# Rescheduling the second hidden half, its transposes and its Winograd sums across the FFN seam, with the product-3 sum and its store semaphores moved to another buffer

A Trainium2 kernel in raw Bass, reviewed for correctness before it was run.

## The reference

~~~python
import jax, jax.numpy as jnp
from jax import lax
import numpy as np
D_MODEL = 2048
BATCH = 1
SEQ = 512
DEPTH = 1
HEAD_DIM = 64
ATTN_HEADS = 16
ATTN_KV_HEADS = 4
ATTN_GROUP = ATTN_HEADS // ATTN_KV_HEADS
ATTN_WIDTH = ATTN_HEADS * HEAD_DIM
KV_WIDTH = ATTN_KV_HEADS * HEAD_DIM
WINDOW = 128
BLOCK = 128
RWKV_HEADS = 16
RWKV_HEAD_SIZE = 64
RWKV_WIDTH = RWKV_HEADS * RWKV_HEAD_SIZE
DECAY_RANK = 64
ICLR_RANK = 64
VRES_RANK = 32
GATE_RANK = 160
SHIFT_WIDTH = 3 * RWKV_WIDTH + DECAY_RANK + ICLR_RANK + GATE_RANK
FFN_HIDDEN = -(-8 * D_MODEL // (3 * 256)) * 256
IN_SPLITS = (ATTN_WIDTH, KV_WIDTH, KV_WIDTH, SHIFT_WIDTH, D_MODEL, D_MODEL)
N_IN = sum(IN_SPLITS)
NORM_EPS = 1e-5
LNX_EPS = 64e-5
kernel_name = 'hybrid_swa_sink_alibi_rwkv7_gated_swiglu'
def split_last(t, sizes):
    idx = np.cumsum(np.array(sizes))[:-1].tolist()
    return jnp.split(t, idx, axis=-1)
def rms_norm(x, g):
    x32 = x.astype(jnp.float32)
    y = x32 * lax.rsqrt(jnp.mean(x32 * x32, axis=-1, keepdims=True) + NORM_EPS)
    return (y * g.astype(jnp.float32)).astype(x.dtype)
def token_shift_mix(p, mu):
    prev = jnp.pad(p, ((0, 0), (1, 0), (0, 0)))[:, :-1]
    return p + (prev - p) * mu
def alibi_slopes():
    return jnp.exp2(-8.0 * jnp.arange(1, ATTN_HEADS + 1, dtype=jnp.float32) / ATTN_HEADS)
def sliding_window_attention(q, k, v, sinks):
    B, T, _ = q.shape
    nb = T // BLOCK
    qb = q.reshape(B, nb, BLOCK, ATTN_KV_HEADS, ATTN_GROUP, HEAD_DIM)
    kb = k.reshape(B, nb, BLOCK, ATTN_KV_HEADS, HEAD_DIM)
    vb = v.reshape(B, nb, BLOCK, ATTN_KV_HEADS, HEAD_DIM)
    def with_prev(t):
        prev = jnp.concatenate([jnp.zeros_like(t[:, :1]), t[:, :-1]], axis=1)
        return jnp.concatenate([prev, t], axis=2)
    kw, vw = with_prev(kb), with_prev(vb)
    s = jnp.einsum('bnqkgd,bnskd->bnkgqs', qb, kw).astype(jnp.float32) * (HEAD_DIM ** -0.5)
    qi = jnp.arange(BLOCK)[:, None]
    kj = jnp.arange(2 * BLOCK)[None, :]
    dist = BLOCK + qi - kj
    kpos = (jnp.arange(nb)[:, None] - 1) * BLOCK + jnp.arange(2 * BLOCK)[None, :]
    valid = ((dist >= 0) & (dist < WINDOW))[None] & (kpos >= 0)[:, None, :]
    slopes = alibi_slopes().reshape(ATTN_KV_HEADS, ATTN_GROUP)
    s = s - slopes[:, :, None, None] * dist.astype(jnp.float32)
    s = jnp.where(valid[None, :, None, None], s, -jnp.inf)
    sink = jnp.broadcast_to(sinks.astype(jnp.float32).reshape(ATTN_KV_HEADS, ATTN_GROUP, 1, 1),
                            s.shape[:-1] + (1,))
    p = jax.nn.softmax(jnp.concatenate([s, sink], axis=-1), axis=-1)[..., :-1]
    o = jnp.einsum('bnkgqs,bnskd->bnqkgd', p.astype(v.dtype), vw)
    return o.reshape(B, T, ATTN_WIDTH)
def rwkv7_time_mix(r, k, v, dw, da, dg, decay_up, decay_bias, iclr_up, iclr_bias, gate_up,
                   k_k, k_a, r_k, lnx_w, lnx_b):
    B, T, C = r.shape
    H, N = RWKV_HEADS, RWKV_HEAD_SIZE
    f32 = jnp.float32
    w_log = -jax.nn.softplus(-(decay_bias + jnp.tanh(dw) @ decay_up).astype(f32)) - 0.5
    decay = jnp.exp(-jnp.exp(w_log))
    a = jax.nn.sigmoid((iclr_bias + da @ iclr_up).astype(f32))
    g = jax.nn.sigmoid(dg) @ gate_up
    kk = (k * k_k).astype(f32).reshape(B, T, H, N)
    kk = kk / jnp.maximum(jnp.sqrt(jnp.sum(kk * kk, axis=-1, keepdims=True)), 1e-12)
    k_mod = k.astype(f32) * (1.0 + (a - 1.0) * k_a.astype(f32))
    def heads_tm(t):
        return t.astype(f32).reshape(B, T, H, N).transpose(1, 0, 2, 3)
    def step(S, inp):
        r_t, w_t, k_t, v_t, kk_t, a_t = inp
        sa = jnp.einsum('bhij,bhj->bhi', S, -kk_t)
        S = (S * w_t[:, :, None, :] + sa[..., None] * (kk_t * a_t)[:, :, None, :]
             + v_t[..., None] * k_t[:, :, None, :])
        return S, jnp.einsum('bhij,bhj->bhi', S, r_t)
    S0 = jnp.zeros((B, H, N, N), f32)
    _, y = lax.scan(step, S0, (heads_tm(r), heads_tm(decay), heads_tm(k_mod), heads_tm(v),
                               kk.transpose(1, 0, 2, 3), heads_tm(a)))
    y = y.transpose(1, 0, 2, 3)
    mean = jnp.mean(y, axis=-1, keepdims=True)
    var = jnp.mean(jnp.square(y - mean), axis=-1, keepdims=True)
    y = ((y - mean) * lax.rsqrt(var + LNX_EPS)).reshape(B, T, C)
    y = y * lnx_w.astype(f32) + lnx_b.astype(f32)
    r4 = r.astype(f32).reshape(B, T, H, N)
    bonus = jnp.sum(r4 * k_mod.reshape(B, T, H, N) * r_k.astype(f32), axis=-1, keepdims=True)
    y = y + (bonus * v.astype(f32).reshape(B, T, H, N)).reshape(B, T, C)
    return y.astype(r.dtype) * g
def setup_inputs(seed: int = 0) -> dict:
    key = jax.random.key(seed)
    ks = jax.random.split(key, 32)
    L, D, C = DEPTH, D_MODEL, RWKV_WIDTH
    def nrm(k, shape, scale):
        return jax.random.normal(k, shape, jnp.float32) * scale
    def uni(k, shape, lo, hi):
        return jax.random.uniform(k, shape, jnp.float32, lo, hi)
    return {
        'x': nrm(ks[0], (BATCH, SEQ, D), 1.0),
        'norm_mix': 1.0 + nrm(ks[1], (L, D), 0.02),
        'norm_ffn': 1.0 + nrm(ks[2], (L, D), 0.02),
        'norm_final': 1.0 + nrm(ks[3], (D,), 0.02),
        'w_in': nrm(ks[4], (L, D, N_IN), D ** -0.5),
        'attn_sinks': nrm(ks[5], (L, ATTN_HEADS), 0.5),
        'tshift_mix': uni(ks[6], (L, SHIFT_WIDTH), 0.0, 1.0),
        'decay_up': nrm(ks[7], (L, DECAY_RANK, C), 0.1 * DECAY_RANK ** -0.5),
        'decay_bias': uni(ks[8], (L, C), -5.0, 1.0),
        'iclr_up': nrm(ks[9], (L, ICLR_RANK, C), 0.1 * ICLR_RANK ** -0.5),
        'iclr_bias': nrm(ks[10], (L, C), 0.1),
        'gate_up': nrm(ks[11], (L, GATE_RANK, C), GATE_RANK ** -0.5),
        'k_k': 0.85 + nrm(ks[12], (L, C), 0.05),
        'k_a': 1.0 + nrm(ks[13], (L, C), 0.05),
        'r_k': nrm(ks[14], (L, RWKV_HEADS, RWKV_HEAD_SIZE), 0.1),
        'lnx_w': 1.0 + nrm(ks[15], (L, C), 0.02),
        'lnx_b': nrm(ks[16], (L, C), 0.02),
        'vres_down': nrm(ks[17], (L - 1, D, VRES_RANK), D ** -0.5),
        'vres_mix': uni(ks[18], (L - 1, VRES_RANK), 0.0, 1.0),
        'vres_up': nrm(ks[19], (L - 1, VRES_RANK, C), VRES_RANK ** -0.5),
        'vres_bias': 1.0 + nrm(ks[20], (L - 1, C), 0.1),
        'w_branch_attn': nrm(ks[21], (L, ATTN_WIDTH, D), ATTN_WIDTH ** -0.5),
        'w_branch_rwkv': nrm(ks[22], (L, C, D), C ** -0.5),
        'w_out': nrm(ks[23], (L, D, D), D ** -0.5),
        'ffn_gate': nrm(ks[24], (L, D, FFN_HIDDEN), D ** -0.5),
        'ffn_up': nrm(ks[25], (L, D, FFN_HIDDEN), D ** -0.5),
        'ffn_down': nrm(ks[26], (L, FFN_HIDDEN, D), FFN_HIDDEN ** -0.5),
    }
def reference(x, norm_mix, norm_ffn, norm_final, w_in, attn_sinks, tshift_mix, decay_up,
              decay_bias, iclr_up, iclr_bias, gate_up, k_k, k_a, r_k, lnx_w, lnx_b,
              vres_down, vres_mix, vres_up, vres_bias, w_branch_attn, w_branch_rwkv, w_out,
              ffn_gate, ffn_up, ffn_down):
    v_first = None
    for l in range(DEPTH):
        h = rms_norm(x, norm_mix[l])
        p = h @ w_in[l]
        q, k_att, v_att, rw, gate_a, gate_b = split_last(p, IN_SPLITS)
        rw = token_shift_mix(rw, tshift_mix[l])
        r, k, v, dw, da, dg = split_last(
            rw, (RWKV_WIDTH, RWKV_WIDTH, RWKV_WIDTH, DECAY_RANK, ICLR_RANK, GATE_RANK))
        if l == 0:
            v_first = v
        else:
            dv = token_shift_mix(h @ vres_down[l - 1], vres_mix[l - 1])
            v = v + (v_first - v) * jax.nn.sigmoid(vres_bias[l - 1] + dv @ vres_up[l - 1])
        y_attn = sliding_window_attention(q, k_att, v_att, attn_sinks[l])
        y_rwkv = rwkv7_time_mix(r, k, v, dw, da, dg, decay_up[l], decay_bias[l], iclr_up[l],
                                iclr_bias[l], gate_up[l], k_k[l], k_a[l], r_k[l],
                                lnx_w[l], lnx_b[l])
        merged = (jax.nn.sigmoid(gate_a) * (y_attn @ w_branch_attn[l])
                  + jax.nn.sigmoid(gate_b) * (y_rwkv @ w_branch_rwkv[l]))
        x = x + merged @ w_out[l]
        h = rms_norm(x, norm_ffn[l])
        x = x + (jax.nn.silu(h @ ffn_gate[l]) * (h @ ffn_up[l])) @ ffn_down[l]
    return rms_norm(x, norm_final)
_drawn_inputs = setup_inputs
def setup_inputs(seed=0):
    import zlib
    import numpy as np
    out = dict(_drawn_inputs(seed))
    spreads = {}
    factors = {'norm_mix': 4.288,
     'norm_ffn': 13.488,
     'norm_final': 25.405,
     'attn_sinks': 154.244,
     'decay_up': 22.786,
     'iclr_up': 4.41,
     'iclr_bias': 4.307,
     'k_k': 45.403,
     'k_a': 3.442,
     'lnx_w': 64.0,
     'lnx_b': 64.0}
    for name, (base, spread) in spreads.items():
        noise = np.random.default_rng([zlib.crc32(name.encode()), seed]).standard_normal(out[name].shape)
        drawn = base * np.exp(spread * noise) if base else spread * noise
        out[name] = __import__('jax').numpy.asarray(drawn.astype(out[name].dtype))
    for name, factor in factors.items():
        out[name] = (out[name] * factor).astype(out[name].dtype)
    return out
~~~

## The kernel before

This version passed the check below.

Parts that the change does not touch are left out, as marked.

~~~python
import math
from contextlib import ExitStack
import numpy as np
import concourse.bass as bass
from concourse import mybir
P = 128
D_MODEL, T_SEQ = 2048, 512
KD = D_MODEL // P
HEADS, HD = 16, 64
KV_HEADS = 4
GROUP = HEADS // KV_HEADS
WIDTH = HEADS * HD
KV_WIDTH = KV_HEADS * HD
PAIRS = WIDTH // P
BLOCK = 128
OPERAND_ALIGN = 1024
NB = T_SEQ // BLOCK
CHUNK = 64
LEVELS = 5
BASE = 8
BASE_LEVELS = 2
SOLVE_LEVELS = LEVELS - BASE_LEVELS
assert BASE == 2 << BASE_LEVELS
HALF = P // 2
LAMBDA = math.exp(-0.5)
DECAY_RANK, ICLR_RANK, GATE_RANK = 64, 64, 160
FFN_HIDDEN = -(-8 * D_MODEL // (3 * 256)) * 256
GROUPS_F = 4
FG = FFN_HIDDEN // P // GROUPS_F
NORM_EPS, LNX_EPS = 1e-5, 64e-5
POOL_TILES = (8, 6)
OUT_PARTS = (((0, 4), (8, 12), (12, 16), (4, 8)), ((6, 8), (8, 12), (12, 14), (14, 16)))
POOL_PARTS = ((0, 4), (4, 6))
SLOT = KD * P
DSLOT = FG * P
QUARTER = SLOT // 4
LOW_PIECES = 4
STAGES = KV_HEADS // 2
ATT_TILES = 2 + GROUP
LOW0 = STAGES * ATT_TILES
N_LOW = 3
RW0 = LOW0 + N_LOW
RW_TILES = 7
# ... lines 44 to 46 left out
CHUNK_F = 512
CHUNKS = FFN_HIDDEN // CHUNK_F
CT = CHUNK_F // P
HK = KD // 2
HALF_T = T_SEQ // 2
RING = 4
PRODUCTS = (1, 7, 5, 6, 2, 3, 4)
EARLY, LATE = (1, 7, 6), (5, 2, 3, 4)
assert CHUNKS * CHUNK_F == FFN_HIDDEN and 2 * HK == KD
GROUP_PAIRS = (8, 8, 6)
PASSES = 2 * len(GROUP_PAIRS)
STEPS = CHUNKS + PASSES
LAST = STEPS - 1
assert sum(GROUP_PAIRS) * 2 * P == FFN_HIDDEN
S_PAIR = 16 * 2 * 4
S_ROWS = {1: 0, 2: 1, 5: 2, 7: 3, 6: 4, 4: 5, 3: 6}
SPLIT_ORDER = (1, 7, 5, 6, 4, 2, 3)
TURNED = ((0, 22), (0, 12), (0, 11), (0, 21), (1, 22), (1, 11), (1, 12), (1, 21))
C_MUK, C_MUR, C_MUV, C_DB, C_IB, C_KK, C_KA, C_RK, C_LW, C_LB = range(10)
NCST = 10
UNITS = 2 * NB
SPLIT_ROW = PAIRS + PAIRS // 2
ATT_FILL = ({"first": 8, "scores": 4, "probs0": 4, "probs1": 4, "out": 10},
            {"first": 8, "scores": 2, "probs0": 2, "probs1": 2, "out": 4})
FILL_TILE0 = (ATT_TILES, LOW0, RW0)
for _g in range(STAGES):
    assert (NB * (sum(ATT_FILL[_g].values()) - ATT_FILL[_g]["first"]) + ATT_FILL[_g]["first"]
            == (FILL_TILE0[_g + 1] - FILL_TILE0[_g]) * KD)
FILL = {"prep": 4, "tok": 3, "gram": 2, "solve": 3, "base": 7, "level_a": 2, "level_b": 1, "join_a": 2, "join_b": 2,
# ... lines 76 to 94 left out
PARTS = ("u2", "u3", "c22", "c12", "hid1", "c21", "hid2", "t2", "t1", "sa", "sb")
DOWN_PARTS = ("u2", "u3", "c22", "c12", "c21")
LAST_PARTS = ("p7", "p5", "u2")
def part(j, name, a=1):
    if j < CHUNKS:
        return (j * len(PARTS) + PARTS.index(name)) * 2 + a + 1
# ... lines 101 to 148 left out
def build_layer(nc, xT, w_slots, w_ups, w_gu, w_down, norms, pair_cst, low_mu,
                sinks, consts, scan_lq, level_masks, att_cst, out):
    f32, f32r, u8 = mybir.dt.float32, mybir.dt.float32r, mybir.dt.uint8
    ALU, ACT = mybir.AluOpType, mybir.ActivationFunctionType
    AX = mybir.AxisListType.X
    MUL, ADD, SUB = ALU.mult, ALU.add, ALU.subtract
    V, A, PE = nc.vector, nc.scalar, nc.tensor
    gates_dram = nc.dram_tensor("gates_dram", (4 * PAIRS, P, T_SEQ), f32, kind="Internal").ap()
    y_dram = nc.dram_tensor("y_dram", (2 * PAIRS, P, T_SEQ), f32, kind="Internal").ap()
    sum_dram = nc.dram_tensor("sum_dram", (NB, P, D_MODEL), f32, kind="Internal").ap()
    x2_dram = nc.dram_tensor("x2_dram", (KD, P, T_SEQ), f32, kind="Internal").ap()
    s_dram = nc.dram_tensor("s_dram", (len(PRODUCTS), P // 4, 4 * FFN_HIDDEN // 2 // P * HALF_T), f32,
# ... lines 161 to 181 left out
    X = start("X", [KD, T_SEQ])
# ... lines 183 to 221 left out
    Y = rw("Y", [2, NB, P])
# ... lines 223 to 230 left out
    S, SA = rw("S", [P]), rw("SA", [P])
# ... lines 232 to 251 left out
    W_BYTES, H_BYTES = 6 * SLOT * 4, 2 * KD * T_SEQ * 4
# ... lines 253 to 262 left out
    ring_lo = [place(ring_at[i] + 2, f"ring_lo{i}", [CT, P], f32r) for i in range(RING)]
    u2buf, u3buf, c22buf = (place(at, n, [2, CHUNK_F])
                            for at, n in ((176, "u2buf"), (180, "u3buf"), (184, "c22buf")))
    rstd = small("rstd", [4])[:]
    assert small.at <= keep.at - H_BYTES - W_BYTES
# ... lines 268 to 280 left out
    with ExitStack() as ctx:
        def sem(name):
            return ctx.enter_context(nc.semaphore(name))
        dense = [ctx.enter_context(nc.psum_tensor(f"dense{i}", [P, T_SEQ], f32)) for i in range(2)]
        R = [ctx.enter_context(nc.psum_tensor(f"work{i}", [P, T_SEQ], f32)) for i in range(6)]
        RX, RW, RP = (R[3], R[2]), R[4], (R[5], R[0])
        RL = (R[2], R[0])
# ... lines 288 to 335 left out
        attn_half, merge_read = sem("attn_half"), sem("merge_read")
        mrg_ready, m_hi_ready, m_lo_ready = sem("mrg_ready"), sem("m_hi_ready"), sem("m_lo_ready")
        xin_loaded = [sem(f"xin_loaded{s}") for s in range(2)]
        bank_read = sem("bank_read")
        x2_ready, x2sq_ready, acc_ready = sem("x2_ready"), sem("x2sq_ready"), sem("acc_ready")
        h_raw_ready, s_sums_ready = sem("h_raw_ready"), sem("s_sums_ready")
        s_hi_ready, s_lo_ready = sem("s_hi_ready"), sem("s_lo_ready")
        x2_turned, xt_stored, x2_moved = sem("x2_turned"), sem("xt_stored"), sem("x2_moved")
        block_loaded = {11: rows_loaded[0:2], 12: rows_loaded[2:4], 22: rows_loaded[4:6],
                        21: rows_loaded[6:8]}
        rows_before = {11: 48, 12: 48, 22: 32, 21: 32}
        sums_ready, t2_added = sem("sums_ready"), [sem(f"t2_added{h}") for h in range(2)]
        ring_hi_ready, ring_lo_ready, item_done = (
            sem("ring_hi_ready"), sem("ring_lo_ready"), sem("item_done"))
        c_ready, c_read = sem("c_ready"), sem("c_read")
        s12_stored, s57_stored, s64_stored, s3_stored = (
            sem("s12_stored"), sem("s57_stored"), sem("s64_stored"), sem("s3_stored"))
        s_loaded = {1: first_raw[0], 7: first_raw[1], 5: cst_loaded, 6: norms_loaded, 2: att_loaded,
                    4: rw_loaded, 3: ups_loaded[0]}
        s_before = {1: 16, 7: 16, 5: 16, 6: 16, 2: 48, 4: 48, 3: 8 * PAIRS}
        added = {b: sem(f"added{b}") for b in block_at}
        fin1_loaded, gin_before = sem("fin1_loaded"), 8 * KD
        fin0_loaded = {22: gin_loaded[0], 12: gin_loaded[1], 11: xin_loaded[0], 21: xin_loaded[1]}
        fin_ready, fin_squared, fin_turned, resid_copied = (
            sem("fin_ready"), sem("fin_squared"), sem("fin_turned"), sem("resid_copied"))
        tail_mean, tail_root = sem("tail_mean"), sem("tail_root")
        tail_inverse, tail_spread, scale_copied = sem("tail_inverse"), sem("tail_spread"), sem("scale_copied")
        pool_out, out_ready, out_stored = sem("pool_out"), sem("out_ready"), sem("out_stored")
        heads = [slice(e * HD, e * HD + HD) for e in range(2)]
        time_half = [slice(h * HALF_T, (h + 1) * HALF_T) for h in range(2)]
        bank_a, bank_b, bank_c, bank_d = (R[0], R[1]), (R[4], R[5]), (dense[0], dense[1]), (R[2], R[3])
        def blocks(j):
# ... lines 368 to 440 left out
        def _(sp):
# ... lines 442 to 510 left out
            def load_block(j, b):
                for h in range(2):
                    for into, src in block_pieces(j, b, h, b):
                        sp.dma_start(into, src).then_inc(block_loaded[b][h], 16)
            def store_s(j, product, piece, stored):
                cols = s_dram[S_ROWS[product]][:, 4 * j * CHUNK_F:4 * (j + 1) * CHUNK_F]
                placed = cols.rearrange("i (x q n) -> q i x n", q=4, n=32)
# ... lines 518 to 533 left out
            load_block(0, 11)
            sp.wait_ge(tile_done, DOWN0)
            load_block(0, 12)
            load_block(0, 22)
            load_block(0, 21)
            def move_x2(m):
                rows = sum_dram[:].rearrange("t p c -> (t p) c").rearrange(
                    "(b i) (m q n) -> m q i b n", i=32, q=4, n=32)
                turned = x2_dram[m].rearrange("(q i) (b n) -> q i b n", i=32, n=32)
                for q in range(4):
                    sp.dma_start(rows[m, q], turned[q]).then_inc(x2_moved, 16)
            for j in range(LAST):
                if j in (CHUNKS - 1, CHUNKS + 1):
                    sp.wait_ge(s12_stored, S_PAIR * (j - 1))
                    sp.wait_ge(s57_stored, S_PAIR * (j - 1))
                    sp.wait_ge(s64_stored, S_PAIR * (j - 1))
                    sp.wait_ge(s3_stored, S_PAIR // 2 * (j - 1))
                load_s(j, 1)
                load_s(j, 7)
                if j == LAST - 1:
                    for b in (22, 12, 11, 21):
                        sp.wait_ge(added[b], 16 * (PASSES - 2))
                        sp.dma_start(fin1_buf[b][:], sum_rows(1, b)).then_inc(fin1_loaded, 16)
                if 0 < j <= CHUNKS:
                    sp.wait_ge(c_ready, part(j - 1, "t2"))
                    store_s(j - 1, 4, u3buf[:, 1, :], s64_stored)
                    sp.wait_ge(c_ready, part(j - 1, "t1"))
                    store_s(j - 1, 2, c22buf[:, 1, :], s12_stored)
                    store_s(j - 1, 1, c22buf[:, 0, :], s12_stored)
                    sp.wait_ge(c_ready, part(j - 1, "sa"))
                    store_s(j - 1, 5, u2buf[:, 0, :], s57_stored)
                    store_s(j - 1, 7, u2buf[:, 1, :], s57_stored)
                    sp.wait_ge(c_ready, part(j - 1, "sb"))
                    store_s(j - 1, 6, u3buf[:, 0, :], s64_stored)
                    store_s(j - 1, 3, c22buf[:, 1, :], s3_stored)
                if 1 <= j <= HK:
                    sp.wait_ge(xt_stored, 16 * KD)
                    move_x2(2 * j - 2)
                    move_x2(2 * j - 1)
                sp.wait_ge(ring_lo_ready, after(j, 5))
                load_block(j + 1, 11)
                load_s(j, 5)
                load_s(j, 6)
                load_s(j, 2)
                sp.wait_ge(sums_ready, sum_of(j, 4, depth(j) - 1))
                load_block(j + 1, 12)
                sp.wait_ge(ring_lo_ready, after(j, 3))
                load_block(j + 1, 22)
                load_s(j, 3)
                sp.wait_ge(ring_lo_ready, after(j, 4))
# ... lines 584 to 598 left out
        def _(pool):
            def low_part(ix):
# ... lines 601 to 603 left out
                for i in range(LOW_PIECES):
                    at = slice(i * piece, (i + 1) * piece)
                    done = nc.gpsimd.tensor_tensor(wlo[s][:, at], raw[s][:, at],
                                                   whi[s][:, at].bitcast(f32), SUB)
                done.then_inc(lo_ready, 1)
            pool.wait_ge(lo_ready, 3)
# ... lines 610 to 616 left out
            for k in range(SPLIT_ROW, KD - 1):
                pool.wait_ge(yb_hi, k + 1)
                nc.gpsimd.tensor_tensor(H_lo[:, k, :], ystage[:, k, :], H_hi[:, k, :].bitcast(f32), SUB
                                        ).then_inc(rwkv_lo, 1)
            with pool.Fori(1, (DOWN0 - MERGE0) // 2) as i:
# ... lines 622 to 627 left out
            for j in range(STEPS):
                if j > CHUNKS:
                    pool.wait_ge(c_ready, part(j - 1, "c21"))
                    add_sums(j - 1, 21, u3buf)
                for h in range(2):
                    pool.wait_ge(ring_lo_ready, item_of(j, 7, min((h + 1) * HK // 2, depth(j)) - 1) + 1)
                    for into, src in block_pieces(j, 11, h, 12):
                        pool.dma_start(into, src, accum_op=ADD).then_inc(t2_added[h], 16)
                if CHUNKS <= j < LAST:
                    if j == CHUNKS:
                        pool.wait_ge(x2_moved, 16 * 4 * KD)
                    pool.wait_ge(c_ready, part(j, "c22"))
                    add_sums(j, 22, c22buf)
                    pool.wait_ge(c_ready, part(j, "c12"))
                    add_sums(j, 12, u2buf)
                    pool.wait_ge(c_read, copied(j, "c11"))
                    add_sums(j, 11, c22buf)
            for h in range(2):
                pool.wait_ge(scale_copied, h + 1)
# ... lines 647 to 652 left out
        def _(act):
# ... lines 654 to 704 left out
            for g in range(STAGES):
# ... lines 706 to 709 left out
                def exps(d, e):
                    W = 2 * (g * NB + d) + e
# ... lines 712 to 728 left out
                for d in range(NB):
                    D = g * NB + d
# ... lines 731 to 919 left out
            def silu_gate2(j, a):
                act.wait_ge(c_ready, part(j, "c21", a))
                A.activation(rows_of(j, u3buf, a), rows_of(j, u3buf, a), ACT.Silu,
                             scale=rstd[:, 2 + a:3 + a]).then_inc(c_read, 1)
            def sums_of_a(j, a):
                act.wait_ge(item_done, after(j, 2))
                act.wait_ge(added[22], 16 * (j - CHUNKS + 1))
                copy(c22buf[:, a, :], bank_of(j, 1)[a][:]).then_inc(c_read, 1)
            def split_s(j, product, k):
                found = refill(j, product, k)
# ... lines 930 to 962 left out
            for j in range(STEPS):
                seam = 0 < j <= CHUNKS
                down = j >= CHUNKS
                last = j == LAST
                steps_of = range(depth(j))
                for k in steps_of:
                    if j or k >= 4:
                        ring_high(j, 1, k)
                    for e in events(j, k):
                        if seam and e in (6, 7):
                            silu_gate2(j - 1, e - 6)
                if last:
# ... lines 975 to 985 left out
                        s_late(2)
                        store_x2(KD - 1)
                    split_s(j, 5, k)
                for k in steps_of:
                    ring_high(j, 6, k)
                    if j == 0 and k == 2:
                        s_late(3)
                    if j == 0 and k == 6:
                        s_late(4)
                    split_s(j, 6, k)
                    for e in events(j, k):
                        if e in (4, 5):
                            act.wait_ge(item_done, after(j, 1))
                            if seam:
                                act.wait_ge(s57_stored, S_PAIR * j)
                            elif j:
                                act.wait_ge(added[12], 16 * (j - CHUNKS))
                            copy(rows_of(j, u2buf, e - 4), like_rows(j, bank_of(j, 1)[e - 4])
                                 ).then_inc(c_read, 1)
                    if last and k == 0:
                        square_fin(0, 22)
                    if last and k == 2:
                        square_fin(0, 12)
                for k in steps_of:
                    ring_high(j, 2, k)
                    if last and k == 0:
                        square_fin(0, 11)
                    if last and k == 2:
                        turned_fin(0, 22)
                    if last and k == 4:
                        square_fin(0, 21)
# ... lines 1017 to 1058 left out
        def _(dve):
# ... lines 1060 to 1067 left out
            def first_low(s, q):
# ... lines 1069 to 1072 left out
                at = slice(q * QUARTER, (q + 1) * QUARTER)
                V.tensor_tensor(wlo[s][:, at], raw[s][:, at], whi[s][:, at].bitcast(f32), SUB
                                ).then_inc(first_lo if q < 3 else lo_ready, 1)
            def add_square(k):
# ... lines 1077 to 1079 left out
            for q in range(4):
                first_low(0, q)
                for k in range(4 * q, 4 * q + 4):
                    dve.wait_ge(h_hi_ready, k + 1)
                    V.scalar_tensor_tensor(H_lo[:, k, :], X[:, k, :], norm_g[:, 0, k:k + 1],
                                           H_hi[:, k, :].bitcast(f32), MUL, SUB).then_inc(h_lo_ready, 1)
                if q < 2:
                    first_low(1, q)
# ... lines 1088 to 1091 left out
            dve.wait_ge(hi_ready, 3)
            V.tensor_tensor(wlo[0][:], raw[0][:], whi[0][:].bitcast(f32), SUB).then_inc(lo_ready, 1)
            for k in range(6, KD):
                add_square(k)
# ... lines 1096 to 1116 left out
            def shift(dst, mu, scratch=tmp1):
                fence()
                cur, prev = proj[:, 1:T_SEQ + 1], proj[:, 0:T_SEQ]
                V.tensor_tensor(scratch[:], prev, cur, SUB)
                fence()
                V.scalar_tensor_tensor(dst, scratch[:], mu, cur, MUL, ADD).then_inc(shifted, 1)
# ... lines 1123 to 1125 left out
            for g in range(STAGES):
# ... lines 1127 to 1135 left out
                def stats(d, e):
                    D = g * NB + d
                    W = 2 * D + e
# ... lines 1139 to 1155 left out
                    V.tensor_scalar(negmax[s][:], rowmax[s][:], -1.0, None, MUL)
                    V.tensor_tensor(sinkexp[s][:], sinks_e, rowmax[s][:], SUB).then_inc(stats_ready, 1)
                def normalise(d, e):
                    W = 2 * (g * NB + d) + e
# ... lines 1160 to 1182 left out
            def block_constants():
# ... lines 1184 to 1188 left out
                for level in range(BASE_LEVELS):
                    fence()
                    part = second_halves(upper[:], level)
                    V.tensor_tensor(part, part, masks_f32[:, P + level * HALF:P + (level + 1) * HALF]
                                    .rearrange("p (g n) -> p g n", n=2 << level), ADD)
                fence()
# ... lines 1195 to 1207 left out
            for i in range(PAIRS // 2):
                for u in range(2):
# ... lines 1210 to 1235 left out
                    V.tensor_tensor(by_block(csum[:]), by_block(csum[:]),
                                    middle[:].unsqueeze(2).to_broadcast([P, NB, P]), SUB)
                    fence()
                    V.tensor_tensor(carry[:, 0:NB - 1].unsqueeze(2),
                                    by_block(csum[:])[:, 0:NB - 1, P - 1:P],
                                    middle[:, 1:NB].unsqueeze(2), ADD)
                    V.tensor_tensor(zn, by_block(csum[:]), by_block(grow[:]), SUB).then_inc(cum_ready, 1)
                    V.tensor_scalar(tmp2[:], icl[:], 1.0, col(C_KA), SUB, MUL)
                    fence()
# ... lines 1245 to 1361 left out
                    if p == PAIRS - 1:
                        for k in range(PAIRS):
                            dve.wait_ge(yb_hi, k + 1)
                            V.tensor_tensor(H_lo[:, k, :], att_rows[k][:], H_hi[:, k, :].bitcast(f32), SUB
                                            ).then_inc(attn_lo, 1)
                    for place in ("u", "state", "y"):
                        fill(place)
                    def rwkv_low(k, row):
                        dve.wait_ge(yb_hi, k + 1)
                        V.tensor_tensor(H_lo[:, k, :], row, H_hi[:, k, :].bitcast(f32), SUB
                                        ).then_inc(rwkv_lo, 1)
                    dve.wait_ge(var_done, p + 1)
# ... lines 1374 to 1389 left out
            with dve.Fori(0, KD // 2) as i:
                for u in range(2):
# ... lines 1392 to 1400 left out
                    dve.wait_ge(m_hi_ready, m + 1)
                    V.tensor_tensor(tile_of(M_lo, m), mrg[u][:], tile_of(M_hi, m).bitcast(f32), SUB
                                    ).then_inc(m_lo_ready, 1)
            V.memset(sqacc[:], 0.0)
# ... lines 1405 to 1417 left out
            def s_three(k):
                dve.wait_ge(h_raw_ready, k + 1)
                V.tensor_tensor(S_raw[7][:, k, :], S_raw[1][:, k, :], S_raw[5][:, k, :], SUB)
            def s_sums(k):
                dve.wait_ge(h_raw_ready, HK + k + 1)
                fence()
                V.tensor_tensor(S_raw[5][:, k, :], S_raw[5][:, k, :], S_raw[4][:, k, :], ADD)
                fence()
                V.tensor_tensor(S_raw[6][:, k, :], S_raw[5][:, k, :], S_raw[1][:, k, :], SUB)
                fence()
                V.tensor_tensor(S_raw[3][:, k, :], S_raw[2][:, k, :], S_raw[6][:, k, :], SUB
                                ).then_inc(s_sums_ready, 1)
            def s_early_low(k, products=EARLY):
                for product in products:
# ... lines 1432 to 1434 left out
                    V.tensor_tensor(S_lo[product][:, k, :], S_raw[product][:, k, :],
                                    S_hi[product][:, k, :].bitcast(f32), SUB).then_inc(s_lo_ready, 1)
            def of_tile(j, b, k):
                return blocks(j)[b][:, :, k * P:(k + 1) * P]
            def ring_low(j, product, k):
                w = item_of(j, product, k)
                dve.wait_ge(ring_hi_ready, w + 1)
                V.tensor_tensor(ring_lo[w % RING][:], of_tile(j, source[product], k),
                                ring_hi[w % RING][:].bitcast(f32), SUB).then_inc(ring_lo_ready, 1)
            for m in range(KD - 1):
                residual(m)
# ... lines 1446 to 1460 left out
            def t_one(j, k):
                block_wait(dve, j, 12, k)
                V.tensor_tensor(of_tile(j, 11, k), of_tile(j, 12, k), of_tile(j, 11, k), SUB
                                ).then_inc(sums_ready, 1)
            def t_three(j, k):
                block_wait(dve, j, 22, k)
                V.tensor_tensor(of_tile(j, 12, k), of_tile(j, 22, k), of_tile(j, 12, k), SUB
                                ).then_inc(sums_ready, 1)
            def t_four(j, k):
                block_wait(dve, j, 21, k)
                V.tensor_tensor(of_tile(j, 21, k), of_tile(j, 12, k), of_tile(j, 21, k), SUB
                                ).then_inc(sums_ready, 1)
            def s_late_low(place_of, product):
                dve.wait_ge(s_hi_ready, len(EARLY) * HK + place_of + 1)
                V.tensor_tensor(S_lo[product][:], S_raw[product][:], S_hi[product][:].bitcast(f32), SUB
                                ).then_inc(s_lo_ready, 1)
            def hidden1(j, a):
                dve.wait_ge(c_read, copied(j, "silu1", a))
                piece = rows_of(j, u2buf, a)
                V.scalar_tensor_tensor(piece, piece, rstd[:, a:a + 1], like_rows(j, bank_of(j, 2)[a]), MUL, MUL
                                       ).then_inc(c_ready, 1)
            def c_lower1(j, a):
                dve.wait_ge(item_done, after(j, 4))
                fence()
                piece = rows_of(j, u3buf, a)
                V.tensor_tensor(piece, piece, like_rows(j, bank_b[a]), SUB).then_inc(c_ready, 1)
            def hidden2(j, a):
                dve.wait_ge(c_read, copied(j, "silu2", a))
                piece = rows_of(j, c22buf, a)
                V.scalar_tensor_tensor(piece, piece, rstd[:, 2 + a:3 + a], rows_of(j, u3buf, a), MUL, MUL
                                       ).then_inc(c_ready, 1)
            def turn_hidden(into, hidden, half):
                fence()
                V.transpose(into[:, half, :], hidden[:, half, :]).then_inc(c_ready, 1)
            def s_of_hidden(j, i):
                if i == 0:
                    fence()
                    V.tensor_tensor(u2buf[:, 0, :], u3buf[:, 0, :], u3buf[:, 1, :], ADD).then_inc(c_ready, 1)
                if i == 1:
                    V.tensor_tensor(u2buf[:, 1, :], c22buf[:, 0, :], u3buf[:, 0, :], SUB).then_inc(c_ready, 1)
                if i == 2:
                    fence()
                    V.tensor_tensor(u3buf[:, 0, :], u2buf[:, 0, :], c22buf[:, 0, :], SUB).then_inc(c_ready, 1)
                if i == 3:
                    dve.wait_ge(s12_stored, S_PAIR * (j + 1))
                    fence()
                    V.tensor_tensor(c22buf[:, 1, :], c22buf[:, 1, :], u3buf[:, 0, :], SUB).then_inc(c_ready, 1)
            def s_low(j, product, k):
                found = refill(j, product, k)
                if found is None:
                    return
                dve.wait_ge(s_hi_ready, split_count(*found))
                left, pairs = found[1], slice(2 * found[2], 2 * found[2] + 2)
                V.tensor_tensor(S_lo[left][:, pairs, :], S_raw[left][:, pairs, :],
                                S_hi[left][:, pairs, :].bitcast(f32), SUB).then_inc(s_lo_ready, 1)
            def add_to(piece, other, op=ADD):
                return V.tensor_tensor(piece, piece, other, op)
            for j in range(STEPS):
                seam = 0 < j <= CHUNKS
                down = j >= CHUNKS
                last = j == LAST
                n = depth(j)
# ... lines 1523 to 1538 left out
                        t_one(j, k)
                    if j and k >= n - 2:
                        fence()
                        t_three(j, k - n + 2)
                    for e in events(j, k):
                        if j and e in (3, 4):
                            c_lower1(j - 1, e - 3)
                for k in range(n):
                    ring_low(j, 7, k)
                    if j == 0 and k == 0:
                        t_one(0, 7)
                        fence()
                        t_three(0, 1)
                    if k + 2 < n:
                        t_three(j, k + 2)
                    if seam and k in (1, 2):
                        hidden2(j - 1, k - 1)
                    if j == 0 and k == 1:
                        dve.wait_ge(ss_done, 2)
                        V.tensor_scalar(rstd, R[2][:, 0:4], 1.0 / D_MODEL, NORM_EPS, MUL, ADD
                                        ).then_inc(ms_ready, 1)
                    if j == 0 and k == 7:
                        s_late_low(0, 5)
                    if j == 0 and k == 6:
                        dve.wait_ge(rms_ready, 2)
                        V.reciprocal(rstd, rstd)
                for k in range(n):
                    ring_low(j, 5, k)
                    if j == 0 and k == 2:
                        turn_x2(KD - 1)
                    if k:
                        s_low(j, 5, k - 1)
                    if j == 0 and k == 7:
                        s_late_low(1, 2)
                    if seam and k in (0, 1):
                        turn_hidden(u3buf, c22buf, k)
                    if seam and k in (2, 3):
                        turn_hidden(c22buf, u2buf, k - 2)
                    if seam and k in (4, 5, 6):
                        s_of_hidden(j - 1, k - 4)
                    if last and k in (2, 3):
                        a = k - 2
                        dve.wait_ge(item_done, after(j, 7))
                        dve.wait_ge(fin1_loaded, 64)
                        add_to(fin1[21][a], bank_of(j, 7)[a][:])
                        add_to(fin1[22][a], bank_of(j, 7)[a][:]).then_inc(c_ready, 1)
                for k in range(n):
                    ring_low(j, 6, k)
                    s_low(j, *((6, k - 1) if k else (5, n - 1)))
                    if seam and k == 1:
                        s_of_hidden(j - 1, 3)
                    if j == 0 and k == 5:
                        s_late_low(2, 3)
                    if last and k in (2, 3):
                        dve.wait_ge(item_done, after(j, 5))
                        fence()
                        add_to(fin1[22][k - 2], bank_d[k - 2][:]).then_inc(c_ready, 1)
                for k in range(n):
                    ring_low(j, 2, k)
                    if k == 0:
                        s_low(j, 6, n - 1)
                    if j == 0 and k == 0:
                        s_late_low(3, 4)
                    if k in (1, 2):
                        fence()
                        t_four(j, k - 1)
                    for e in events(j, k):
                        if e in (3, 4):
                            dve.wait_ge(item_done, after(j, 6))
                            dve.wait_ge(c_read, copied(j, "p1", e - 3))
                            add_to(rows_of(j, u2buf, e - 3), like_rows(j, bank_b[e - 3])).then_inc(c_ready, 1)
                        if not last and e in (5, 6):
                            fence()
                            if seam:
                                dve.wait_ge(s64_stored, S_PAIR * j)
                            elif j:
                                dve.wait_ge(added[21], 16 * (j - CHUNKS))
                            V.tensor_tensor(rows_of(j, u3buf, e - 5), rows_of(j, u2buf, e - 5),
                                            like_rows(j, bank_of(j, 7)[e - 5]), ADD).then_inc(c_ready, 1)
                        if not last and e == 7:
                            if seam:
                                dve.wait_ge(s12_stored, S_PAIR * j)
                                dve.wait_ge(s3_stored, S_PAIR // 2 * j)
                            elif j:
                                dve.wait_ge(added[11], 16 * (j - CHUNKS))
                            else:
                                dve.wait_ge(xt_stored, 16 * KD)
                            fence()
                            for a in range(2):
                                V.tensor_tensor(rows_of(j, c22buf, a), rows_of(j, u3buf, a),
                                                like_rows(j, bank_d[a]), ADD).then_inc(c_ready, 1)
                    if last and k == 4:
                        fence()
                        for a in range(2):
                            add_to(fin1[12][a], u2buf[:, a, :])
                    if last and k == 5:
                        for a in range(2):
                            add_to(fin1[21][a], u2buf[:, a, :])
                for k in range(n):
                    ring_low(j, 3, k)
# ... lines 1639 to 1643 left out
                    if last and k == 0:
                        for a in range(2):
                            add_to(fin1[22][a], u2buf[:, a, :]).then_inc(fin_ready, 1)
                    if last and k in (2, 3):
                        dve.wait_ge(item_done, after(j, 2))
                        add_to(fin1[11][k - 2], bank_of(j, 1)[k - 2][:]).then_inc(fin_ready, 1)
                for k in range(n):
# ... lines 1651 to 1656 left out
                    for e in events(j, k):
                        if not last and e in (3, 4):
                            dve.wait_ge(item_done, after(j, 3))
                            fence()
                            add_to(rows_of(j, u2buf, e - 3), like_rows(j, bank_d[e - 3])).then_inc(c_ready, 1)
                        if not down and e in (5, 6):
                            fence()
# ... lines 1664 to 1687 left out
            for a in range(2):
                add_to(fin1[21][a], bank_b[a][:], SUB).then_inc(fin_ready, 1)
            scale_out(0, POOL_TILES[0], 10)
            tail_average(1)
# ... lines 1692 to 1696 left out
        def _(pe):
# ... lines 1698 to 1734 left out
            for g in range(STAGES):
# ... lines 1736 to 1756 left out
                def turn(d, e):
                    W = 2 * (g * NB + d) + e
# ... lines 1759 to 1774 left out
                for d in range(NB):
                    D = g * NB + d
# ... lines 1777 to 2059 left out
            for j in range(LAST):
                n, seam = depth(j), 0 < j <= CHUNKS
                if j:
                    pe.wait_ge(c_ready, part(j - 1, "u3"))
                s_wait(j, 1)
                gate_up_items(j, 1, range(n))
# ... lines 2066 to 2074 left out
                if seam:
                    pe.wait_ge(c_ready, part(j - 1, "hid1"))
                s_wait(j, 7)
                gate_up_items(j, 7, range(n))
# ... lines 2079 to 2081 left out
                else:
                    pe.wait_ge(c_ready, part(j - 1, "c12"))
                s_wait(j, 5)
                gate_up_items(j, 5, range(n))
                if j:
                    pe.wait_ge(c_ready, part(j - 1, "c21"))
                s_wait(j, 6)
                gate_up_items(j, 6, range(n))
# ... lines 2090 to 2094 left out
                if j == 0:
                    pe.wait_ge(s_lo_ready, len(EARLY) * HK + 3)
                pe.wait_ge(c_ready, part(j, "c22"))
                s_wait(j, 3)
                gate_up_items(j, 3, range(n))
# ... lines 2100 to 2113 left out
            n = depth(LAST)
            pe.wait_ge(c_ready, part(LAST - 1, "u3"))
            gate_up_items(LAST, 1, range(n))
            pe.wait_ge(c_read, copied(LAST - 1, "c11"))
            gate_up_items(LAST, 7, range(n))
            pe.wait_ge(c_ready, part(LAST - 1, "c12"))
            gate_up_items(LAST, 5, range(n))
            pe.wait_ge(c_ready, part(LAST - 1, "c21"))
            gate_up_items(LAST, 6, range(4))
            pe.wait_ge(c_ready, part(LAST, "p7"))
            pe.wait_ge(fin0_loaded[22], gin_before + 32)
            turn_fin(0, 22)
# ... lines 2126 to 2135 left out
            gate_up_items(LAST, 2, range(5, n))
            pe.wait_ge(c_ready, part(LAST, "p5"))
            gate_up_items(LAST, 3, range(2))
            pe.wait_ge(resid_copied, 3)
# ... lines 2140 to 2144 left out
            turn_fin(1, 22)
            pe.wait_ge(c_ready, part(LAST, "u2"))
            gate_up_items(LAST, 4, range(2))
            pe.wait_ge(fin_ready, fin_count(11))
# ... lines 2149 to 2185 left out
def kernel(**inputs):
# ... lines 2187 to 2235 left out
    args = {n: nc.dram_tensor(n, v.shape, mybir.dt.from_np(v.dtype), kind="ExternalInput").ap()
            for n, v in arrays.items()}
    out = nc.dram_tensor("out", (KD, P, T_SEQ), mybir.dt.float32, kind="ExternalOutput").ap()
# ... lines 2239 to 2242 left out
~~~

## The change

At each seam of the FFN the vector engine finishes the previous chunk's hidden values, transposes them, forms the left sums of the seven-product scheme, and the sync queue stores them to `s_dram`. The change spreads that work later: `hidden2` moves from the product-7 loop into the product-5 loop, the transposes and sums follow it, and the last two sums land in the product-6 loop. The product-3 sum is now built in `u3buf[:, 1, :]`, so it waits only for the early product-4 store and no longer for products 1 and 2. The store semaphores are regrouped as `s6_stored` and `s43_stored`, and the scalar engine gets one more wait before it reuses `u2buf`.

~~~diff
--- before.py
+++ after.py
@@ -347,10 +347,10 @@
         sums_ready, t2_added = sem("sums_ready"), [sem(f"t2_added{h}") for h in range(2)]
         ring_hi_ready, ring_lo_ready, item_done = (
             sem("ring_hi_ready"), sem("ring_lo_ready"), sem("item_done"))
         c_ready, c_read = sem("c_ready"), sem("c_read")
-        s12_stored, s57_stored, s64_stored, s3_stored = (
-            sem("s12_stored"), sem("s57_stored"), sem("s64_stored"), sem("s3_stored"))
+        s12_stored, s57_stored, s6_stored, s43_stored = (
+            sem("s12_stored"), sem("s57_stored"), sem("s6_stored"), sem("s43_stored"))
         s_loaded = {1: first_raw[0], 7: first_raw[1], 5: cst_loaded, 6: norms_loaded, 2: att_loaded,
                     4: rw_loaded, 3: ups_loaded[0]}
         s_before = {1: 16, 7: 16, 5: 16, 6: 16, 2: 48, 4: 48, 3: 8 * PAIRS}
         added = {b: sem(f"added{b}") for b in block_at}
@@ -545,28 +545,29 @@
             for j in range(LAST):
                 if j in (CHUNKS - 1, CHUNKS + 1):
                     sp.wait_ge(s12_stored, S_PAIR * (j - 1))
                     sp.wait_ge(s57_stored, S_PAIR * (j - 1))
-                    sp.wait_ge(s64_stored, S_PAIR * (j - 1))
-                    sp.wait_ge(s3_stored, S_PAIR // 2 * (j - 1))
+                    sp.wait_ge(s6_stored, S_PAIR // 2 * (j - 1))
+                    sp.wait_ge(s43_stored, S_PAIR * (j - 1))
                 load_s(j, 1)
                 load_s(j, 7)
                 if j == LAST - 1:
                     for b in (22, 12, 11, 21):
                         sp.wait_ge(added[b], 16 * (PASSES - 2))
                         sp.dma_start(fin1_buf[b][:], sum_rows(1, b)).then_inc(fin1_loaded, 16)
                 if 0 < j <= CHUNKS:
                     sp.wait_ge(c_ready, part(j - 1, "t2"))
-                    store_s(j - 1, 4, u3buf[:, 1, :], s64_stored)
+                    store_s(j - 1, 4, u3buf[:, 1, :], s43_stored)
                     sp.wait_ge(c_ready, part(j - 1, "t1"))
                     store_s(j - 1, 2, c22buf[:, 1, :], s12_stored)
                     store_s(j - 1, 1, c22buf[:, 0, :], s12_stored)
                     sp.wait_ge(c_ready, part(j - 1, "sa"))
                     store_s(j - 1, 5, u2buf[:, 0, :], s57_stored)
                     store_s(j - 1, 7, u2buf[:, 1, :], s57_stored)
-                    sp.wait_ge(c_ready, part(j - 1, "sb"))
-                    store_s(j - 1, 6, u3buf[:, 0, :], s64_stored)
-                    store_s(j - 1, 3, c22buf[:, 1, :], s3_stored)
+                    sp.wait_ge(c_ready, part(j - 1, "sb", 0))
+                    store_s(j - 1, 6, u3buf[:, 0, :], s6_stored)
+                    sp.wait_ge(c_ready, part(j - 1, "sb", 1))
+                    store_s(j - 1, 3, u3buf[:, 1, :], s43_stored)
                 if 1 <= j <= HK:
                     sp.wait_ge(xt_stored, 16 * KD)
                     move_x2(2 * j - 2)
                     move_x2(2 * j - 1)
@@ -997,8 +998,9 @@
                         if e in (4, 5):
                             act.wait_ge(item_done, after(j, 1))
                             if seam:
                                 act.wait_ge(s57_stored, S_PAIR * j)
+                                act.wait_ge(c_ready, part(j - 1, "sb", 0))
                             elif j:
                                 act.wait_ge(added[12], 16 * (j - CHUNKS))
                             copy(rows_of(j, u2buf, e - 4), like_rows(j, bank_of(j, 1)[e - 4])
                                  ).then_inc(c_read, 1)
@@ -1501,11 +1503,11 @@
                 if i == 2:
                     fence()
                     V.tensor_tensor(u3buf[:, 0, :], u2buf[:, 0, :], c22buf[:, 0, :], SUB).then_inc(c_ready, 1)
                 if i == 3:
-                    dve.wait_ge(s12_stored, S_PAIR * (j + 1))
-                    fence()
-                    V.tensor_tensor(c22buf[:, 1, :], c22buf[:, 1, :], u3buf[:, 0, :], SUB).then_inc(c_ready, 1)
+                    dve.wait_ge(s43_stored, S_PAIR * j + S_PAIR // 2)
+                    fence()
+                    V.tensor_tensor(u3buf[:, 1, :], c22buf[:, 1, :], u3buf[:, 0, :], SUB).then_inc(c_ready, 1)
             def s_low(j, product, k):
                 found = refill(j, product, k)
                 if found is None:
                     return
@@ -1550,10 +1552,8 @@
                         fence()
                         t_three(0, 1)
                     if k + 2 < n:
                         t_three(j, k + 2)
-                    if seam and k in (1, 2):
-                        hidden2(j - 1, k - 1)
                     if j == 0 and k == 1:
                         dve.wait_ge(ss_done, 2)
                         V.tensor_scalar(rstd, R[2][:, 0:4], 1.0 / D_MODEL, NORM_EPS, MUL, ADD
                                         ).then_inc(ms_ready, 1)
@@ -1570,13 +1570,15 @@
                         s_low(j, 5, k - 1)
                     if j == 0 and k == 7:
                         s_late_low(1, 2)
                     if seam and k in (0, 1):
-                        turn_hidden(u3buf, c22buf, k)
+                        hidden2(j - 1, k)
                     if seam and k in (2, 3):
-                        turn_hidden(c22buf, u2buf, k - 2)
-                    if seam and k in (4, 5, 6):
-                        s_of_hidden(j - 1, k - 4)
+                        turn_hidden(u3buf, c22buf, k - 2)
+                    if seam and k in (4, 5):
+                        turn_hidden(c22buf, u2buf, k - 4)
+                    if seam and k in (6, 7):
+                        s_of_hidden(j - 1, k - 6)
                     if last and k in (2, 3):
                         a = k - 2
                         dve.wait_ge(item_done, after(j, 7))
                         dve.wait_ge(fin1_loaded, 64)
@@ -1584,10 +1586,10 @@
                         add_to(fin1[22][a], bank_of(j, 7)[a][:]).then_inc(c_ready, 1)
                 for k in range(n):
                     ring_low(j, 6, k)
                     s_low(j, *((6, k - 1) if k else (5, n - 1)))
-                    if seam and k == 1:
-                        s_of_hidden(j - 1, 3)
+                    if seam and k in (0, 1):
+                        s_of_hidden(j - 1, 2 + k)
                     if j == 0 and k == 5:
                         s_late_low(2, 3)
                     if last and k in (2, 3):
                         dve.wait_ge(item_done, after(j, 5))
@@ -1609,17 +1611,17 @@
                             add_to(rows_of(j, u2buf, e - 3), like_rows(j, bank_b[e - 3])).then_inc(c_ready, 1)
                         if not last and e in (5, 6):
                             fence()
                             if seam:
-                                dve.wait_ge(s64_stored, S_PAIR * j)
+                                dve.wait_ge(s6_stored, S_PAIR // 2 * j)
+                                dve.wait_ge(s43_stored, S_PAIR * j)
                             elif j:
                                 dve.wait_ge(added[21], 16 * (j - CHUNKS))
                             V.tensor_tensor(rows_of(j, u3buf, e - 5), rows_of(j, u2buf, e - 5),
                                             like_rows(j, bank_of(j, 7)[e - 5]), ADD).then_inc(c_ready, 1)
                         if not last and e == 7:
                             if seam:
                                 dve.wait_ge(s12_stored, S_PAIR * j)
-                                dve.wait_ge(s3_stored, S_PAIR // 2 * j)
                             elif j:
                                 dve.wait_ge(added[11], 16 * (j - CHUNKS))
                             else:
                                 dve.wait_ge(xt_stored, 16 * KD)
~~~

## The check

The check is the build for the chip, then a run in the instruction-level simulator with its race detector on. The run must end, and the outputs must be finite and agree with the reference within bounds. The ways it can end:

A. it passes
B. a data race: two accesses to the same memory (SBUF, PSUM or DRAM) that nothing orders, a PSUM bank conflict among them
C. a semaphore race: a wait that different increments can meet, or an increment or clear that is not ordered with a wait and can change what the wait sees
D. deadlock or hang: instructions wait on each other for ever, whether the build finds the cycle, the simulator stops, or the run times out
E. NaN or inf turns up in an output or on the way
F. wrong values: finite, but they differ from the reference by more than the check allows
G. a read of memory that was never written or still holds another tile's data, or an access out of bounds
H. the build refuses the kernel: no space, an operand or instruction that the hardware rules do not allow, or a check of the builder such as low-precision accumulation
I. the chip stops the program with an error

## The review, before the run

**Order of `c_ready`.** One counter is read through `part(j, name, a)`, so the vector engine must increment in `PARTS` order.
- In the new seam, c21 is in the product-1 loop and hid2 is in loop 5 at k=0,1.
- t2 follows at k=2,3, t1 at k=4,5, and sa at k=6,7. sb is in loop 6 at k=0,1.
- u2 of the new step comes later, in loop 2, so the order holds.
- k=7 needs n=8. At j=CHUNKS=11 the old code already used k=6, and the group depths are 8, 8, 6, so n is 8 on every seam trip.

**`u3buf[:, 1, :]`, the new home of product 3.** It holds t2 half 1, stored as product 4 after `part(j - 1, "t2")`.
- The overwrite waits on `s43_stored, S_PAIR * j + S_PAIR // 2`, where j is the chunk c.
- `S_PAIR` is 128 and one product's store gives 4×16=64.
- Chunks 0..c-1 give 128c and product 4 of chunk c gives 64. Product 3 of chunk c is issued only after sb 1, so the threshold equals everything issued.
- Product 3 of c-1 had already landed, because loop 2 waited for `S_PAIR * j` before u3. No different increments can meet this wait.
- Its other vector reader, i=0, is fenced off.

**`u3buf` reuse at e 5,6.** It waits `s6_stored` at 64j and `s43_stored` at 128j. Both halves are covered, and each value is the full issued count.

**`u2buf[:, 0, :]`, the riskiest place.** `s_of_hidden(…, 2)` reads it, now after `ring_low(j, 6, 0)`.
- The scalar engine's p1 copy overwrites it in the same loop.
- `s57_stored` follows only sa, and ring back-pressure no longer implies that the read is finished.
- The added `act.wait_ge(c_ready, part(j - 1, "sb", 0))` is exactly the increment of that reading instruction.
- i=3 does not read `u2buf`, so a=0 is enough.

**`c22buf`.** Products 1 and 2 are its only remaining stores, and e==7 keeps `s12_stored` at 128j. i=3 now only reads `c22buf[:, 1, :]`, and the same-engine overwrite follows a `fence()`. Dropping the `s3_stored` wait is right because that store now reads `u3buf`.

**Same-engine hazards.** The Trainium skill's VectorE page says the DRAIN does not make a same-engine read-after-write safe, so the fences matter.
- `turn_hidden` fences, and so do i=0, 2 and 3.
- i=1 has no fence. It reads t1 half 0 and t2 half 0 and overwrites `u2buf[:, 1, :]`, last read at k=5. The fence of i=0 at k=6 covers all three.
- `hidden2` waits on silu2, and its older `c22buf` writes lie behind the fence in `c_lower1`.

**Deadlock.** The scalar engine's new wait is in loop 6 at e 4,5.
- The vector instruction it needs requires ring item (6,0) and the splits of loop 5, all issued earlier by the scalar engine.
- The vector wait before i=3 needs store 4, which the sync queue issues on t2, already incremented.
- The sync queue reached sb 1 at loop 6, k=1 in the old version too, so later `load_block` calls are held no longer by program order.
- `load_s(j, 1)` and `load_s(j, 7)` still precede the store waits.

**DRAM side.** At j=10 the sync waits ask 9 chunks (s6: 576, s43: 1152). At j=12 they ask 11 (704, 1408). Both equal what has been issued. All four semaphores are still waited, so later loads of products 3, 4 and 6 are ordered.

**Values.** Product 3 is still `c22buf[:, 1, :] - u3buf[:, 0, :]`, with the same shape, dtype and store layout. Product 6 stays in `u3buf[:, 0, :]` and is stored after sb 0.

**Left over.** A use of an old semaphore name or an ordering on hid2 in the omitted lines cannot be excluded. The visible tensor-engine waits name u3, hid1, c12, c21 and c22, and on the last step p7, p5 and u2, none of which moved. Least trust: the `u2buf` handover between the vector read in loop 6 and the scalar copy.

A 0.87, B 0.05, C 0.02, D 0.03, E 0.003, F 0.015, G 0.004, H 0.006, I 0.002

Forecast: A

## The result

The version passed the check.

## An earlier try

An earlier version of this change failed with a data race:

~~~text
RaceCondition: Single-core race (core 0)
WRITE(u2buf_200) without proper synchronization with prior op READ(u2buf_200) which is DVE instruction #1416, but this WRITE is only synchronized with DVE instructions through #1415.
Prior Instruction I-9179 : DVE TensorTensor out=[dt.float32@u3buf_201_set:[[1024, 128], [1, 512]]] in=[dt.float32@u2buf_200_set:[[1024, 128], [1, 512]], dt.float32@c22buf_202_set:[[1024, 128], [1, 512]]] op=AluOpType.subtract  update:S[c_ready]++1
Current Instruction I-3425 : ACT Activation wait:S[s57_stored]>=128 out=[dt.float32@u2buf_200_set:[[1024, 128], [256, 4], [1, 128]]] in=[dt.float32@dense0_set:[[512, 128], [1, 512]], 0, 1, 0] func=ActivationFunctionType.Copy  update:S[c_read]++1
~~~

From that version to this one:

~~~diff
--- before.py
+++ after.py
@@ -993,18 +993,19 @@
                         s_late(3)
                     if j == 0 and k == 6:
                         s_late(4)
                     split_s(j, 6, k)
                     for e in events(j, k):
                         if e in (4, 5):
                             act.wait_ge(item_done, after(j, 1))
                             if seam:
                                 act.wait_ge(s57_stored, S_PAIR * j)
+                                act.wait_ge(c_ready, part(j - 1, "sb", 0))
                             elif j:
                                 act.wait_ge(added[12], 16 * (j - CHUNKS))
                             copy(rows_of(j, u2buf, e - 4), like_rows(j, bank_of(j, 1)[e - 4])
                                  ).then_inc(c_read, 1)
                     if last and k == 0:
                         square_fin(0, 22)
                     if last and k == 2:
                         square_fin(0, 12)
                 for k in steps_of:
~~~

## Why

The version passed, so the orders below held in the run. The earlier try shows which one was tight.

**`u2buf` between the vector read and the scalar copy.** The change moves `s_of_hidden(j - 1, 2)` to k=0 of the product-6 loop. It reads `u2buf[:, 0, :]`. The scalar copy that overwrites `u2buf` stands in the same loop, at events 4 and 5.
- On seam trips the earlier try had there, besides the wait on `item_done`, `act.wait_ge(s57_stored, S_PAIR * j)` alone. That counts the stores of products 5 and 7. Those stores are issued after a wait for `sa` and before the waits for `sb`, so the count says nothing about a vector read made after `sa`.
- The detector reported the copy ordered after vector instruction #1415, with the read as #1416. The wait value 128 equals `S_PAIR * 1`, so this is trip j=1.
- The remedy is `act.wait_ge(c_ready, part(j - 1, "sb", 0))`. For chunk 0 this is (0·11+10)·2+0+1 = 21. Ten parts of two increments come first, so 21 is the increment of the reading instruction itself. A wait for the whole of `sa`, 20, would be one short.
- The copy's output in the report is `[[1024, 128], [256, 4], [1, 128]]`: four runs of 128, 256 apart, across the 1024 elements. Either copy therefore touches both halves of `u2buf`, so the wait must stand before the first of them. The scalar queue is in order, so it then covers the second.

**`u3buf[:, 1, :]`, new home of product 3.** The product-4 store reads it before the sum overwrites it. The order is `dve.wait_ge(s43_stored, S_PAIR * j + S_PAIR // 2)`.
- Chunks before j give 128j, and product 4 of chunk j gives 64.
- Product 3 of chunk j is issued only after `part(j - 1, "sb", 1)` in the sync queue's numbering, which is after this write.
- Product 3 of the preceding chunk had landed, because `dve.wait_ge(s43_stored, S_PAIR * j)` stood before the earlier `u3buf` write. The threshold is therefore all that was issued.
- The old `s12_stored` wait counts the stores of products 1 and 2, not the product-4 store.

**`u3buf` reuse at events 5 and 6.** Products 6, 4 and 3 are now read from it by DMA. The two waits, `S_PAIR // 2 * j` on `s6_stored` and `S_PAIR * j` on `s43_stored`, cover all three.

**`c22buf` reuse at event 7.** Only products 1 and 2 are stored from it now, and `s12_stored` covers them. Product 3's sum still reads `c22buf[:, 1, :]`, on the same engine, with a `fence()` before the overwrite. Dropping `s3_stored` is therefore sound.

**Order of the counter.** `hidden2`, the transposes and the sums moved together and kept `PARTS` order. The sums at k=6 and 7 need eight trips. Eleven chunks make j=11 the last seam. The old code already ran k=6 there and the group depths are 8, 8, 6, so eight trips fit. With six trips the `sa` increments would never be made there (not run).

**No cycle.** In code order the scalar engine issues ring item (6, 0) and the splits of loop 5 first, then reaches the copy at events 4 and 5. By the printed waits, what the vector engine needs from the scalar engine up to that instruction is issued earlier in the scalar engine's program. The vector wait before the product-3 sum needs the product-4 store, issued on `t2`, which is incremented earlier.

**Not settled.** The lines of `ring_high` are left out. How the version before the change ordered the copy after the read is therefore inferred: ring back-pressure reached far enough when the read stood earlier. What instruction #1415 is, and whether the schedule is faster, is not shown.

## On a chip

A simulator pass leaves real timing open, above all vector reads of bytes that the vector engine has just written, where a `fence()` is the order shown. The Trainium skill's page "VectorE: DVE Perf Modes" says the pipeline drain alone does not make this safe; the body of `fence()` is not among the printed lines, and no chip run is shown.

## The review in hindsight

The review was right, and the deciding step was naming the `u2buf` handover as the riskiest place and matching the new wait to "exactly the increment of that reading instruction". The earlier try raced at that very place with that one line missing. The statement that `s57_stored` follows only `sa` is also what the report bears out.

One step rested on less than it said. "ring back-pressure no longer implies that the read is finished" was stated without a line, since the body of `ring_high` is left out; the earlier try confirms it.

The review spoke of the copy overwriting `u2buf[:, 0, :]` without saying which rows `rows_of` picks; the body of that function is left out. The report shows that a copy spans both halves, so the wait is needed before either copy. The code has it there, so the conclusion stands.

The sums 64, 576, 704, 1152 and 1408, the trip count of eight, and the dropped `s3_stored` wait were worked out correctly.

## What to carry to other kernels

When a read is moved later in one engine's program, list every other engine that overwrites the buffer and find the wait that covers the read at its new place. A wait on a DMA's completion does not by itself cover a compute read made after the DMA was released, and an order that came from elsewhere can fall short by one instruction. Check that the overwrite is ordered after the last reading instruction of each engine that reads the buffer, by a wait that covers that read or, for a read on the same engine, by a wait or a `fence()` as here. When a result moves to another buffer, move its store's semaphore into the reuse waits of that buffer, and check that each threshold equals everything issued so far.
